# A change to a kernel

A Trainium2 kernel in raw Bass. Each change is traced through the code before it is run; then its result is given, and at the end why.

## The inputs

From the reference program:

~~~python
D_MODEL = 1024
BATCH = 1
SEQ = 2048
DEPTH = 1
DN_HEADS = 4
DN_HEAD_DIM = 128
DN_WIDTH = DN_HEADS * DN_HEAD_DIM
DN_CONV = 5
DN_CHUNK = 64
N_DIR = 2
SWA_Q_HEADS = 8
SWA_KV_HEADS = 2
SWA_HEAD_DIM = 64
SWA_WIDTH = SWA_Q_HEADS * SWA_HEAD_DIM
SWA_KV_WIDTH = SWA_KV_HEADS * SWA_HEAD_DIM
WINDOW = 128
BLOCK = 128
ROPE_THETA = 10000.0
EPS = 1e-6
MIX_WIDTH = DN_WIDTH + SWA_WIDTH
SPLITS = (DN_WIDTH, DN_WIDTH, DN_WIDTH, DN_WIDTH, N_DIR * DN_HEADS, N_DIR * DN_HEADS,
          SWA_WIDTH, SWA_KV_WIDTH, SWA_KV_WIDTH, SWA_WIDTH)
IN_WIDTH = 4 * DN_WIDTH + 2 * N_DIR * DN_HEADS + 2 * SWA_WIDTH + 2 * SWA_KV_WIDTH
CHUNK = 64
N_LEFT_CHUNKS = 8
BAND = (N_LEFT_CHUNKS + 1) * CHUNK
ATT_HEADS = 8
ATT_HEAD_DIM = 64
D_ATT = ATT_HEADS * ATT_HEAD_DIM
D_CONV = D_MODEL // 2
CONV_WIDTH = 3
MAX_REL = 128
N_REL = 2 * MAX_REL + 1
NEG_BIG = -1e30
IN_SIZES = (D_ATT, D_ATT, D_ATT, D_ATT, D_CONV, D_CONV, D_CONV, D_CONV, D_MODEL, D_MODEL)
IN_COLS = sum(IN_SIZES)
def setup_inputs(seed=0):
    out = dict(first_inputs(seed))
    for name, value in second_inputs(seed + 1).items():
        if name != "x":
            out[name + "_2"] = value
    return out
def setup_inputs(seed=0):
    import zlib
    import numpy as np
    out = dict(_drawn_inputs(seed))
    spreads = {}
    factors = {'norm_w': 3.812,
     'dn_out_norm_w': 19.309,
     'swa_q_norm_w': 8.0,
     'swa_k_norm_w': 8.0,
     'swa_sinks': 8.0,
     'rel_bias_2': 64.0,
     'conv_b_2': 64.0,
     'norm_g_2': 8.0,
     'w_att_out_2': 5.694}
    for name, (base, spread) in spreads.items():
        noise = np.random.default_rng([zlib.crc32(name.encode()), seed]).standard_normal(out[name].shape)
        drawn = base * np.exp(spread * noise) if base else spread * noise
        out[name] = __import__('jax').numpy.asarray(drawn.astype(out[name].dtype))
    for name, factor in factors.items():
        out[name] = (out[name] * factor).astype(out[name].dtype)
    return out
~~~

## The kernel

This version passes the check below. Parts that the changes do not touch are left out, as marked.

~~~python
from contextlib import ExitStack
import numpy as np
import concourse.bass as bass
from concourse import mybir
F32 = mybir.dt.float32
F32R = mybir.dt.float32r
I32 = mybir.dt.int32
ALU = mybir.AluOpType
ACT = mybir.ActivationFunctionType
AX_X = mybir.AxisListType.X
P = 128
SEQ = 2048
TILES = SEQ // P
DM = 1024
KT = DM // P
EPS = 1e-6
NCOL = 512
GROUPS = SEQ // NCOL
DN_HEADS = 4
DN_W = DN_HEADS * P
DN_TAPS = 5
DN_TILES = 3 * DN_W // P
GATES = 8
# ... lines 24 to 35 left out
START = 1
# ... lines 37 to 48 left out
    def sb(self, name, shape, dt=F32):
        return self.stack.enter_context(self.nc.sbuf_tensor(f"{self.name}_{name}", shape, dt))
    def ps(self, name, shape):
        return self.stack.enter_context(self.nc.psum_tensor(f"{self.name}_{name}", shape, F32))
    def sem(self, name):
        self.used.append(self.nc.alloc_semaphore(f"{self.name}_{name}"))
        engines = (self.nc.gpsimd, self.nc.scalar, self.nc.vector, self.nc.tensor, self.nc.sync)
        engines[len(self.used) % len(engines)].sem_inc(self.used[-1], START)
        return self.used[-1]
    def sems(self, name, n):
        return [self.sem(f"{name}{i}") for i in range(n)]
def split_products(nc, out, parts, first=True, last=True):
    n = len(parts)
    for i, (ah, al, bh, bl) in enumerate(parts):
        nc.tensor.matmul(out, ah, bh, start=(first and i == 0), stop=False)
        nc.tensor.matmul(out, ah, bl, start=False, stop=False)
        mm = nc.tensor.matmul(out, al, bh, start=False, stop=(last and i == n - 1))
    return mm
def of_pair(j, t):
    return 2 * j + t, t % 2, j + t // 2
def tile_pairs(eng, step, peel=1):
    H = TILES // 2
    with eng.Fori(0, H - peel) as j:
# ... lines 72 to 76 left out
def norm_transpose(nc, name, x, norm_row, consts, hi, lo):
    with Ctx(nc, name) as c:
# ... lines 79 to 85 left out
        w_in = c.sem("w_in")
# ... lines 87 to 94 left out
        hi_ready = c.sems("hi_ready", 4)
        lo_ready = c.sems("lo_ready", 4)
        block = c.stack.enter_context(nc.Block())
        N = TILES // 4
        def pairs(eng, step, first=lambda: None):
            first()
            with eng.Fori(0, N - 1) as j:
                for p in range(2):
                    step(j, p, True)
            for p in range(2):
                step(N - 1, p, p == 0)
# ... lines 106 to 108 left out
        def _(sp):
            for s in S:
                sp.dma_start(xb[s][:], x[s]).then_inc(x_in[s], 16)
                if s == 1:
                    sp.dma_start(wrow[:], norm_row.to_broadcast([P, DM])).then_inc(w_in, 16)
                    sp.dma_start(ident[:], consts[:, C_ID * P:(C_ID + 1) * P]).then_inc(const_in, 16)
            with sp.Fori(0, N - 1) as j:
# ... lines 116 to 120 left out
        def _(act):
            def roots(j, p):
                q = p % 2
                for e, (s, u, at) in enumerate(slots(j, p)):
                    act.wait_ge(x_in[s], 16 * u + 16 + START)
                    act.wait_ge(turned[s], u + START)
                    nc.scalar.activation(xs[s][:], xb[s][:], ACT.Square,
                                         accum_out=stat[q][:, 0, e:e + 1]).then_inc(sumsq[q], 1)
                act.wait_ge(var_ready[q], j + p // 2 + 1 + START)
                nc.scalar.activation(stat[q][:, 2, :], stat[q][:, 1, :], ACT.Sqrt).then_inc(rms_ready[q], 1)
            def step(j, p, more):
                if more:
                    roots(j, p + 1)
                for s, u, at in slots(j, p):
                    act.wait_ge(turned[s], u + 1 + START)
                    nc.scalar.copy(hi[:, :, bass.ds(at, P)], pt[s][:].rearrange("p (k t) -> p k t", k=KT)).then_inc(
                        hi_ready[s], 1)
            pairs(act, step, lambda: roots(0, 0))
        @block.vector
        def _(dve):
            def norms(j, p):
                q = p % 2
                u = j + p // 2
                dve.wait_ge(sumsq[q], 2 * u + 2 + START)
                nc.vector.tensor_scalar(stat[q][:, 1, :], stat[q][:, 0, :], 1.0 / DM, EPS, ALU.mult,
                                        ALU.add).then_inc(var_ready[q], 1)
                dve.wait_ge(rms_ready[q], u + 1 + START)
                nc.vector.reciprocal(stat[q][:, 3, :], stat[q][:, 2, :]).then_inc(rstd_ready[q], 1)
                dve.wait_ge(rstd_ready[q], u + 1 + START)
                for e, (s, u, at) in enumerate(slots(j, p)):
                    nc.vector.scalar_tensor_tensor(out=xs[s][:], in0=xb[s][:], scalar=stat[q][:, 3, e:e + 1],
                                                   in1=wrow[:], op0=ALU.mult, op1=ALU.mult).then_inc(xs_ready[s], 1)
            def step(j, p, more):
                if more:
                    norms(j, p + 1)
                for s, u, at in slots(j, p):
                    dve.wait_ge(hi_ready[s], u + 1 + START)
                    nc.vector.tensor_tensor(lo[:, :, bass.ds(at, P)], pt[s][:].rearrange("p (k t) -> p k t", k=KT),
                                            hi[:, :, bass.ds(at, P)].bitcast(F32), ALU.subtract).then_inc(
                                                lo_ready[s], 1)
            dve.wait_ge(w_in, 16 + START)
            pairs(dve, step, lambda: norms(0, 0))
        @block.tensor
        def _(pe):
            pe.wait_ge(const_in, 16 + START)
            with pe.Fori(0, N) as j:
                for s in S:
                    pe.wait_ge(xs_ready[s], j + 1 + START)
                    pe.wait_ge(lo_ready[s], j + START)
                    for k in range(KT):
                        at = slice(k * P, (k + 1) * P)
                        mm = nc.tensor.transpose(pt[s][:, at], xs[s][:, at], ident[:])
                    mm.then_inc(turned[s], 1)
def weight_tiles(c):
    raw = [c.sb(f"wraw{s}", [P, KT, P]) for s in range(2)]
    whi = [c.sb(f"whi{s}", [P, KT, P], F32R) for s in range(2)]
    wlo = [c.sb(f"wlo{s}", [P, KT, P], F32R) for s in range(2)]
    return raw, whi, wlo
def feature_tile(nc, out, whi, wlo, hi, lo):
    for g in range(GROUPS):
        at = slice(g * NCOL, (g + 1) * NCOL)
        mm = split_products(nc, out[:, at], [(whi[:, k, :], wlo[:, k, :], hi[:, k, at], lo[:, k, at])
                                             for k in range(KT)])
# ... lines 184 to 195 stand in the diff
        product = c.sems("product", 2)
        copied = c.sems("copied", 2)
        edges = c.sem("edges")
# ... lines 199 to 277 stand in the diff
        whi = c.sb("whi", [P, KT, width], F32R)
        wlo = c.sb("wlo", [P, KT, width], F32R)
        ob = [c.sb(f"ob{s}", [P, width]) for s in range(2)]
        pp = [c.ps(f"pp{s}", [P, NCOL]) for s in range(2)]
        w_in = c.sems("w_in", 4)
        hi_ready = c.sems("hi_ready", 4)
        lo_ready = c.sems("lo_ready", 4)
        product = c.sems("product", 2)
        copied = c.sems("copied", 2)
        stored = c.sems("stored", 2)
        block = c.stack.enter_context(nc.Block())
        H = TILES // 2
        pieces = [slice(a * KT // 4, (a + 1) * KT // 4) for a in range(4)]
        @block.sync
        def _(sp):
            def store(g, t):
                sp.wait_ge(copied[t % 2], g * H + t // 2 + 1 + START)
                sp.dma_start(out[t, :, bass.ds(g * width, width)], ob[t % 2][:]).then_inc(stored[t % 2], 16)
            def step(g, more):
                if more:
                    for a, ks in enumerate(pieces):
                        sp.wait_ge(lo_ready[a], g + 1 + START)
                        sp.dma_start(raw[:, ks, :], w_groups[g + 1][:, ks, :]).then_inc(w_in[a], 16)
                for t in range(TILES):
                    store(g, t)
            for a, ks in enumerate(pieces):
                sp.dma_start(raw[:, ks, :], w_groups[0][:, ks, :]).then_inc(w_in[a], 16)
            if n_groups > 1:
                with sp.Fori(0, n_groups - 1) as g:
                    step(g, True)
            step(n_groups - 1, False)
            for s in range(2):
                sp.wait_ge(stored[s], 16 * H * n_groups + START)
        @block.scalar
        def _(act):
            with act.Fori(0, n_groups) as g:
                for s in range(2):
                    act.wait_ge(product[s], g * H + START)
                for a, ks in enumerate(pieces):
                    act.wait_ge(w_in[a], 16 * g + 16 + START)
                    nc.scalar.copy(whi[:, ks, :], raw[:, ks, :]).then_inc(hi_ready[a], 1)
                for t in range(TILES):
                    s = t % 2
                    act.wait_ge(product[s], g * H + t // 2 + 1 + START)
                    act.wait_ge(stored[s], g * (16 * H) + 16 * (t // 2) + START)
                    nc.scalar.activation(ob[s][:], pp[s][:, 0:width], func).then_inc(copied[s], 1)
        @block.vector
        def _(dve):
            with dve.Fori(0, n_groups) as g:
                for a, ks in enumerate(pieces):
                    dve.wait_ge(hi_ready[a], g + 1 + START)
                    nc.vector.tensor_tensor(wlo[:, ks, :], raw[:, ks, :], whi[:, ks, :].bitcast(F32),
                                            ALU.subtract).then_inc(lo_ready[a], 1)
        @block.tensor
        def _(pe):
            with pe.Fori(0, n_groups) as g:
                for t in range(TILES):
                    s = t % 2
                    at = slice(t * P, (t + 1) * P)
                    pe.wait_ge(copied[s], g * H + t // 2 + START)
                    for a, ks in enumerate(pieces):
                        if t == 0:
                            pe.wait_ge(lo_ready[a], g + 1 + START)
                        mm = split_products(nc, pp[s][:, 0:width],
                                            [(hi[:, k, at], lo[:, k, at], whi[:, k, :], wlo[:, k, :])
                                             for k in range(ks.start, ks.stop)], first=(a == 0), last=(a == 3))
                    mm.then_inc(product[s], 1)
def rows_prepare(nc, w_groups, hi, lo, rows, consts, qkv, pack):
    WR = ROW_GROUP
# ... lines 347 to 350 left out
    with Ctx(nc, "rp") as c:
        S = range(2)
        raw = [c.sb(f"wraw{s}", [P, 2, WR]) for s in S]
        whi = c.sb("whi", [P, KT, WR], F32R)
        wlo = c.sb("wlo", [P, KT, WR], F32R)
# ... lines 356 to 363 left out
        pp = [c.ps(f"pp{s}", [P, NCOL]) for s in S]
# ... lines 365 to 370 left out
        w_in = c.sems("w_in", 2)
        hi_ready = c.sems("hi_ready", 2)
        lo_ready = c.sems("lo_ready", 2)
        product = c.sems("product", 2)
        copied = c.sems("copied", 2)
# ... lines 376 to 395 left out
        def pieces(a):
            return slice(2 * a, 2 * a + 2)
        @block.sync
        def _(sp):
            def load_w(n):
                s = n % 2
                if n >= 2:
                    sp.wait_ge(lo_ready[s], n // 2 + START)
                sp.dma_start(raw[s][:], w_groups[n // 4][:, pieces(n % 4), :]).then_inc(w_in[s], 16)
# ... lines 405 to 422 left out
            def store_rows(u):
                s = u % 2
                g, t = divmod(u, TILES)
                sp.wait_ge(copied[s], u // 2 + 1 + START)
# ... lines 427 to 459 left out
        def _(pe):
# ... lines 461 to 471 left out
            def turn_fm(v):
# ... lines 473 to 475 left out
                for h in S:
                    at = slice(h * P, (h + 1) * P)
# ... lines 478 to 480 left out
            def unit(u, part):
                s = u % 2
                g, t = divmod(u, TILES)
                at = slice(t * P, (t + 1) * P)
                if part == 0:
                    pe.wait_ge(copied[s], u // 2 + START)
                for a in range(2 * part, 2 * part + 2):
                    if t == 0:
                        pe.wait_ge(lo_ready[a % 2], 2 * g + a // 2 + 1 + START)
                    mm = split_products(nc, pp[s][:, 0:WR], [(hi[:, k, at], lo[:, k, at], whi[:, k, :], wlo[:, k, :])
                                                             for k in range(2 * a, 2 * a + 2)],
                                        first=(a == 0), last=(a == 3))
                if part == 1:
                    mm.then_inc(product[s], 1)
            def gram(v):
# ... lines 496 to 499 left out
                for h in S:
                    at = slice(h * P, (h + 1) * P)
# ... lines 502 to 514 left out
        def _(act):
            def split_hi(n):
                s = n % 2
                act.wait_ge(w_in[s], 16 * (n // 2) + 16 + START)
                nc.scalar.copy(whi[:, pieces(n % 4), :], raw[s][:]).then_inc(hi_ready[s], 1)
            def front(v):
# ... lines 521 to 524 left out
                nc.scalar.copy(out[v % 2][:, 2, :], v_p[:, 0:2, :].rearrange("p h t -> p (h t)")).then_inc(v_copied, 1)
# ... lines 526 to 528 left out
            def evict(u):
                s = u % 2
                act.wait_ge(product[s], u // 2 + 1 + START)
                act.wait_ge(rows_stored[s], 16 * (u // 2) + START)
                nc.scalar.copy(ob[s][:], pp[s][:, 0:WR]).then_inc(copied[s], 1)
            split_hi(0)
            split_hi(1)
            front(0)
            split_hi(2)
            root(0)
            split_hi(3)
            for v in range(HALVES):
                s = v % 2
                if v == TILES:
                    evict(v - 1)
                    for n in range(4, 8):
                        split_hi(n)
# ... lines 546 to 553 left out
                nc.scalar.copy(out[s][:, 3:5, :], fm_p[:].rearrange("p (a h) t -> p a (h t)", a=2)).then_inc(fm_copied, 1)
                act.wait_ge(gram_done, v + 1 + START)
                nc.scalar.copy(out[s][:, 6, :], kk_p[:, 0:2, :].rearrange("p h t -> p (h t)")).then_inc(kk_copied, 1)
            evict(UNITS - 1)
        @block.vector
        def _(dve):
            def split_lo(n):
                s = n % 2
                dve.wait_ge(hi_ready[s], n // 2 + 1 + START)
                nc.vector.tensor_tensor(wlo[:, pieces(n % 4), :], raw[s][:], whi[:, pieces(n % 4), :].bitcast(F32),
                                        ALU.subtract).then_inc(lo_ready[s], 1)
            def front(v):
# ... lines 566 to 569 left out
                nc.vector.tensor_scalar(norm[:, 0, :], norm[:, 3, :], EPS, None, ALU.add).then_inc(eps_added, 1)
# ... lines 571 to 582 left out
            split_lo(0)
            split_lo(1)
            front(0)
            split_lo(2)
            split_lo(3)
            dve.wait_ge(const_in, 32 + START)
            for v in range(HALVES):
                s = v % 2
                if v == TILES:
                    for n in range(4, 8):
                        split_lo(n)
# ... lines 594 to 605 left out
def delta_gates(nc, consts, rows, dt_bias, a_log, gates):
    N = TILES * GATES
    with Ctx(nc, "dg") as c:
# ... lines 609 to 625 left out
        sums = c.ps("sums", [P, 2, NCOL])
# ... lines 627 to 630 left out
        stored = c.sem("stored")
# ... lines 632 to 648 left out
        def _(act):
# ... lines 650 to 659 left out
            for d in range(2):
                nc.scalar.activation(pk[:, d, :, GA + G_EREST, :], rest[:, :, 4 * d:4 * d + 4], ACT.Exp)
                act_ins = nc.scalar.activation(
                    pk[:, d, :, GA + G_ETOT, :],
                    sums[:, 1, 0:N].rearrange("p (t g) -> p t g", g=GATES)[:, :, 4 * d:4 * d + 4], ACT.Exp)
                act_ins.then_inc(act_step, 1)
            nc.scalar.copy(pk[:, 0, :, G_CUM, :], cum[:, :, 0:4])
            nc.scalar.copy(pk[:, 1, :, G_CUM, :], cum[:, :, 4:8]).then_inc(act_step, 1)
        @block.vector
        def _(dve):
            bc = [P, TILES, GATES]
            dve.wait_ge(loaded, 80 + START)
            nc.vector.tensor_tensor(x[:], logits[:, :, GATES:2 * GATES], bias[:].unsqueeze(1).to_broadcast(bc),
                                    ALU.add).then_inc(dve_step, 1)
# ... lines 674 to 678 left out
            nc.vector.tensor_scalar(e[:], e[:], 1.0, None, ALU.add).then_inc(dve_step, 1)
            dve.wait_ge(act_step, 4 + START)
            nc.vector.scalar_tensor_tensor(out=soft[:], in0=x[:], scalar=0.0, in1=ln[:], op0=ALU.max,
                                           op1=ALU.add).then_inc(dve_step, 1)
# ... lines 683 to 688 left out
            nc.vector.tensor_copy(cum[:].rearrange("p t g -> p (t g)"), sums[:, 0, 0:N]).then_inc(dve_step, 1)
            dve.wait_ge(dve_step, 8 + START)
            nc.vector.tensor_tensor(rest[:].rearrange("p t g -> p (t g)"), sums[:, 1, 0:N],
                                    cum[:].rearrange("p t g -> p (t g)"), ALU.subtract).then_inc(dve_step, 1)
            dve.wait_ge(act_step, 5 + START)
            for d in range(2):
                at = slice(4 * d, 4 * d + 4)
# ... lines 696 to 701 left out
        def _(pe):
            pe.wait_ge(dve_step, 7 + START)
            cums = sums[:, 0, 0:N].rearrange("p (t g) -> p t g", g=GATES)
            for d in range(2):
                at = slice(4 * d, 4 * d + 4)
                nc.tensor.matmul(cums[:, :, at], tri[:, d, :], g[:, :, at], start=True, stop=True).then_inc(pe_step, 1)
            nc.tensor.matmul(sums[:, 1, 0:N], tri[:, 2, :], g[:].rearrange("p t g -> p (t g)"), start=True,
                             stop=True).then_inc(pe_step, 1)
def delta_scan(nc, consts, z_masks, t1_masks, pack, gates, o):
# ... lines 711 to 716 left out
    at_half = [slice(g * HP, (g + 1) * HP) for g in B]
    cols = [slice(h * P, (h + 1) * P) for h in range(4)]
    with Ctx(nc, "ds") as c:
# ... lines 720 to 778 left out
        stored = c.sems("stored", 2)
# ... lines 780 to 812 left out
            def step(j, b, more):
                i = 2 * j + b
                if more > 2:
                    for d in D:
                        sp.wait_ge(m_done[d], i + 3 + START)
                        load_early(i + 3, d)
                for d in D:
                    sp.wait_ge(o_copied[d], i + 1 + START)
                    sp.dma_start(o[d, tile_of(d, i)], ob[d][:]).then_inc(stored[d], 16)
                    if more > 1:
                        sp.wait_ge(state_done[d], i + 1 + START)
                        load_pack(i + 2, b, d)
# ... lines 825 to 865 left out
            def step(j, b, more):
                i = 2 * j + b
                if more:
                    for d in D:
                        intra(i + 1, j + b, 1 - b, d)
                    for d in D:
                        gate_q(i + 1, 1 - b, d)
                    for d in D:
                        gate_v(i + 1, j + b, 1 - b, d)
                    for d in D:
                        gate_k(i + 1, 1 - b, d)
# ... lines 877 to 889 left out
        def _(dve):
            def lower(i, b, d):
                dve.wait_ge(decay_done[d], i + 1 + START)
                for h in range(4):
                    ins = nc.vector.scalar_tensor_tensor(out=neg_m[d][b][:, h, :], in0=kk[d][:, cols[h]],
# ... lines 895 to 919 left out
            def state_term(i, b, d):
# ... lines 921 to 923 left out
                for h in range(4):
                    ins = nc.vector.scalar_tensor_tensor(
                        out=vd[d][:, h, :], in0=ps[d][:, 2, cols[h]], scalar=gb[d][b][:, G_NBETAE, h:h + 1],
                        in1=vb[d][:, h, :], op0=ALU.mult, op1=ALU.add)
                ins.then_inc(vd_done[d], 1)
            def next_state(i, b, d):
                dve.wait_ge(kv_done[d], i + 1 + START)
                for h in range(4):
                    ins = nc.vector.scalar_tensor_tensor(out=state[d][:, h, :], in0=state[d][:, h, :],
                                                         scalar=gb[d][b][:, G_ETOT, h:h + 1],
                                                         in1=ps[d][:, 2, cols[h]], op0=ALU.mult, op1=ALU.add)
# ... lines 935 to 982 left out
        def _(act):
            def differences(i, d, pair):
# ... lines 985 to 988 left out
                for h in (2 * pair, 2 * pair + 1):
                    ins = nc.scalar.activation(dec[d][:, h, :], ps[d][:, 3, cols[h]], ACT.Abs, scale=-1.0,
# ... lines 991 to 998 left out
            def copy_u1(k, d):
                act.wait_ge(u1_turned[d], k + 1 + START)
                act.wait_ge(uf_copied[d], k + START)
                nc.scalar.copy(u[d][:], ps[d][:, 1, 0:4 * HP].rearrange("p (h t) -> p h t", h=4)).then_inc(
                    u_copied[d], 1)
            def copy_t(k, n, d):
# ... lines 1005 to 1007 left out
                if n == 1:
                    nc.scalar.copy(tt[d][:], turned).then_inc(t_copied[d], 1)
                else:
                    nc.scalar.copy(half(tt[d][rows], LEVELS[n], d), half(turned, LEVELS[n], d)).then_inc(t_copied[d], 1)
# ... lines 1012 to 1019 left out
            def copy_vnew(i, d):
                act.wait_ge(vnew_done[d], i + 1 + START)
                act.wait_ge(o_done[d], i + START)
                nc.scalar.copy(vnew[d][:], heads(ps[d][:, 2, :])).then_inc(vnew_copied[d], 1)
            def copy_o(i, d):
                act.wait_ge(o_done[d], i + 1 + START)
                act.wait_ge(stored[d], 16 * i + START)
                nc.scalar.copy(ob[d][:], ps[d][:, 3, :]).then_inc(o_copied[d], 1)
# ... lines 1028 to 1242 left out
def gates_rope(nc, w_tiles, hi, lo, gate_out, consts, rows, norm_row, cos, sin, out):
# ... lines 1244 to 1249 left out
    with Ctx(nc, "gr") as c:
        S = range(2)
        raw = c.sb("wraw", [P, KT, P])
        whi = [c.sb(f"whi{s}", [P, KT, P], F32R) for s in S]
        wlo = [c.sb(f"wlo{s}", [P, KT, P], F32R) for s in S]
# ... lines 1255 to 1267 left out
        pp = [c.ps(f"pp{s}", [P, NCOL]) for s in S]
        pt = [c.ps(f"pt{s}", [P, 1024]) for s in S]
        const_in = c.sem("const_in")
        w_in = c.sem("w_in")
        hi_ready = c.sems("hi_ready", 2)
        lo_ready = c.sems("lo_ready", 2)
        product = c.sems("product", 2)
        copied = c.sems("copied", 2)
        stored = c.sems("stored", 2)
# ... lines 1277 to 1295 left out
        def _(sp):
# ... lines 1297 to 1310 left out
            def load_w(n):
                sp.dma_start(raw[:], w_tiles[n]).then_inc(w_in, 16)
            def store(u):
                s = u % 2
                sp.wait_ge(copied[s], u // 2 + 1 + START)
                sp.dma_start(gate_out[u // 4, :, (u % 4) * NCOL:(u % 4 + 1) * NCOL], ob[s][:]).then_inc(stored[s], 16)
# ... lines 1317 to 1327 left out
            sp.wait_ge(lo_ready[0], 1 + START)
            load_w(1)
            for p in range(PAIRS):
# ... lines 1331 to 1336 left out
                if p % 2 == 0 and p // 2 + 2 < 4:
                    sp.wait_ge(lo_ready[(p // 2 + 1) % 2], (p // 2 + 1) // 2 + 1 + START)
# ... lines 1339 to 1376 left out
        def _(dve):
            def split_lo(n):
                s = n % 2
                dve.wait_ge(hi_ready[s], n // 2 + 1 + START)
                nc.vector.tensor_tensor(wlo[s][:], raw[:], whi[s][:].bitcast(F32), ALU.subtract).then_inc(lo_ready[s], 1)
# ... lines 1382 to 1391 left out
            def add_eps(p):
# ... lines 1393 to 1395 left out
                nc.vector.tensor_scalar(st[s][:, 1], st[s][:, 0], 1.0 / HD, EPS, ALU.mult, ALU.add).then_inc(
# ... lines 1397 to 1401 left out
            def rotate(t):
# ... lines 1403 to 1416 left out
                nc.vector.tensor_tensor(xc[:], xc[:], xr[s][:], ALU.add).then_inc(added[s], 1)
# ... lines 1418 to 1446 left out
        def _(act):
            def split_hi(n):
                s = n % 2
                act.wait_ge(w_in, 16 * n + 16 + START)
                if n >= 2:
                    for e in S:
                        act.wait_ge(product[e], 2 * (n - 1) + START)
                nc.scalar.copy(whi[s][:], raw[:]).then_inc(hi_ready[s], 1)
            def evict(u):
                s = u % 2
                act.wait_ge(product[s], u // 2 + 1 + START)
                act.wait_ge(stored[s], 16 * (u // 2) + START)
                nc.scalar.activation(ob[s][:], pp[s][:], ACT.Silu).then_inc(copied[s], 1)
# ... lines 1460 to 1468 left out
            def copy_turned(t):
# ... lines 1470 to 1472 left out
                nc.scalar.copy(yt[:].rearrange("p a t -> p (a t)"), pt[s][:, 0:5 * P]).then_inc(turn_copied[s], 1)
# ... lines 1474 to 1499 left out
        def _(pe):
            def unit(u):
# ... lines 1502 to 1504 left out
                if g == 0:
                    pe.wait_ge(lo_ready[n % 2], n // 2 + 1 + START)
                pe.wait_ge(copied[s], u // 2 + START)
                split_products(nc, pp[s][:], [(whi[n % 2][:, k, :], wlo[n % 2][:, k, :], hi[:, k, at], lo[:, k, at])
                                              for k in range(KT)]).then_inc(product[s], 1)
# ... lines 1510 to 1524 left out
def attention(nc, name, consts, load_tile, n_kt, bias_of, bias_shape, load_bias, sink_rows, lanes, shapes, span, out,
# ... lines 1526 to 1531 left out
    G = range(2)
    PAIRS = 4
    with Ctx(nc, name) as c:
# ... lines 1535 to 1578 left out
        stored = c.sems("stored", 2)
# ... lines 1580 to 1705 left out
        def _(dve):
# ... lines 1707 to 1711 left out
            def denominators(now, half):
# ... lines 1713 to 1716 left out
                if sinks:
                    dve.wait_ge(sink_exp[half], t + 1 + START)
                    nc.vector.tensor_tensor(den[s][:, 0, at], den[s][:, 0, at], den[s][:, 2, at], ALU.add).then_inc(
# ... lines 1720 to 1736 left out
            def sink_minus_max(now, half):
# ... lines 1738 to 1741 left out
                nc.vector.tensor_tensor(den[s][:, 1, at], nmx[s][:, at], sink[:, 0, at], ALU.add).then_inc(
# ... lines 1743 to 1783 left out
        def _(act):
# ... lines 1785 to 1795 left out
            def copy_turned(now, m, g):
# ... lines 1797 to 1800 left out
                nc.scalar.copy(prt[m % 2][g][:, 0:n * P], t_ps[:, 0:n * P]).then_inc(pt_copied[g], 1)
# ... lines 1802 to 1806 left out
            def copy_spread(now, half):
                t, u, s, lo, n, b0 = now
                act.wait_ge(spread_done[half], t + 1 + START)
                nc.scalar.copy(rd[half][:], o_ps[half][:, 2:4, :]).then_inc(rd_copied[half], 1)
# ... lines 1811 to 1841 left out
def mix_output(nc, consts, delta_o, norm_row, sw_fm, gate_rows, gate_fm, raw, x, out):
    W = DN_W
    with Ctx(nc, "mo") as c:
# ... lines 1845 to 1847 left out
        whi = c.sb("whi", [P, KT, DM], F32R)
        wlo = c.sb("wlo", [P, KT, DM], F32R)
# ... lines 1850 to 1860 left out
        pp = [c.ps(f"pp{s}", [P, DM]) for s in S]
# ... lines 1862 to 1881 left out
            def step(j, t, follow):
                i, s, u = of_pair(j, t)
                sp.wait_ge(m["added"][s], u + 1 + START)
                sp.dma_start(out[i], xin[s][:]).then_inc(m["stored"][s], 16)
                if follow > 1:
                    sp.wait_ge(m["stored"][s], 16 * u + 16 + START)
                    sp.wait_ge(const_in, 32 + START)
                    load_x(sp, j, t + 2)
# ... lines 1890 to 1899 left out
        def _(pool):
            with pool.Fori(0, H) as j:
                for s in S:
                    pool.wait_ge(m["rows_in"][s], 80 * j + 80 + START)
                    nc.gpsimd.tensor_tensor(of[s][:, 0, :], of[s][:, 0, :], of[s][:, 1, :], ALU.add).then_inc(
# ... lines 1905 to 1910 left out
        def _(dve):
            def rows(j, t):
# ... lines 1913 to 1918 left out
                nc.vector.tensor_scalar(st[s][:, 1, :], st[s][:, 0, :], 1.0 / P, EPS, ALU.mult, ALU.add).then_inc(
# ... lines 1920 to 1933 left out
            def split_lo(j, t):
                i, s, u = of_pair(j, t)
                dve.wait_ge(m["hi_ready"][s], u + 1 + START)
                nc.vector.tensor_tensor(mlo[s][:, 0:4, :], pt[s][:].rearrange("p (k t) -> p k t", k=4),
                                        mhi[s][:, 0:4, :].bitcast(F32), ALU.subtract)
                nc.vector.tensor_tensor(mlo[s][:, 4:8, :], sw[s][:], mhi[s][:, 4:8, :].bitcast(F32),
                                        ALU.subtract).then_inc(m["lo_ready"][s], 1)
            def step(j, t, follow):
                i, s, u = of_pair(j, t)
                if follow > 0:
                    split_lo(j, t + 1)
                if follow > 1:
                    rows(j, t + 2)
                dve.wait_ge(m["product"][s], u + 1 + START)
                dve.wait_ge(m["x_in"][s], 16 * u + 16 + START)
                nc.vector.tensor_tensor(xin[s][:], pp[s][:], xin[s][:], ALU.add).then_inc(m["added"][s], 1)
# ... lines 1950 to 1960 left out
        def _(act):
# ... lines 1962 to 1965 left out
            def split_hi(j, t):
                i, s, u = of_pair(j, t)
                act.wait_ge(m["turned"][s], u + 1 + START)
                act.wait_ge(m["product"][s], u + START)
                nc.scalar.copy(mhi[s][:, 0:4, :], pt[s][:].rearrange("p (k t) -> p k t", k=4))
                act.wait_ge(m["sw_gated"][s], u + 1 + START)
                nc.scalar.copy(mhi[s][:, 4:8, :], sw[s][:]).then_inc(m["hi_ready"][s], 1)
            def step(j, t, follow):
                i, s, u = of_pair(j, t)
                if follow > 0:
                    split_hi(j, t + 1)
                if follow > 2:
                    act.wait_ge(m["lo_ready"][1 - s], u + s + 1 + START)
                    act.wait_ge(const_in, 32 + START)
                    load_rows(act, j, t + 3)
                if follow > 1:
                    root(j, t + 2)
            for a in range(4):
                at = slice(a * KT // 4, (a + 1) * KT // 4)
                nc.scalar.copy(whi[:, at, :], raw[:, at, :]).then_inc(whi_ready[a], 1)
            root(0, 0)
            split_hi(0, 0)
            act.wait_ge(m["lo_ready"][0], 1 + START)
# ... lines 1989 to 1992 left out
        def _(pe):
            def turn(j, t):
                i, s, u = of_pair(j, t)
                pe.wait_ge(m["gated"][s], u + 1 + START)
                pe.wait_ge(m["lo_ready"][s], u + START)
# ... lines 1998 to 2000 left out
            def step(j, t, follow):
                i, s, u = of_pair(j, t)
                if follow > 0:
                    turn(j, t + 1)
                pe.wait_ge(m["lo_ready"][s], u + 1 + START)
                pe.wait_ge(m["added"][s], u + START)
                for a in (0, NCOL):
                    mm = split_products(nc, pp[s][:, a:a + NCOL],
                                        [(mhi[s][:, k, :], mlo[s][:, k, :], whi[:, k, a:a + NCOL],
                                          wlo[:, k, a:a + NCOL]) for k in range(KT)])
                mm.then_inc(m["product"][s], 1)
# ... lines 2012 to 2016 left out
def project_features(nc, name, w_tiles, n_tiles, hi, lo, out, func):
    with Ctx(nc, name) as c:
        raw, whi, wlo = weight_tiles(c)
        S = range(2)
        ob = [c.sb(f"ob{s}", [P, SEQ]) for s in S]
        pp = [c.ps(f"pp{s}", [P, SEQ]) for s in S]
        w_in = c.sems("w_in", 2)
        hi_ready = c.sems("hi_ready", 2)
        lo_ready = c.sems("lo_ready", 2)
        product = c.sems("product", 2)
        copied = c.sems("copied", 2)
        stored = c.sems("stored", 2)
        block = c.stack.enter_context(nc.Block())
        N = n_tiles // 2
        @block.sync
        def _(sp):
            def step(j, more):
                for s in S:
                    if more:
                        sp.wait_ge(lo_ready[s], j + 1 + START)
                        sp.dma_start(raw[s][:], w_tiles[2 * j + (2 + s)]).then_inc(w_in[s], 16)
                for s in S:
                    sp.wait_ge(copied[s], j + 1 + START)
                    sp.dma_start(out[2 * j + s], ob[s][:]).then_inc(stored[s], 16)
# ... lines 2041 to 2048 left out
        def _(act):
            def split_hi(j, s):
                act.wait_ge(w_in[s], 16 * j + 16 + START)
                nc.scalar.copy(whi[s][:], raw[s][:]).then_inc(hi_ready[s], 1)
            def step(j, more):
                for s in S:
                    act.wait_ge(product[s], j + 1 + START)
                    if more:
                        split_hi(j + 1, s)
                    act.wait_ge(stored[s], 16 * j + START)
                    nc.scalar.activation(ob[s][:], pp[s][:], func).then_inc(copied[s], 1)
# ... lines 2060 to 2078 left out
def project_gated_conv(nc, w_tiles, conv_w, hi, lo, out):
    PAD = 2
    with Ctx(nc, "gc") as c:
        raw, whi, wlo = weight_tiles(c)
# ... lines 2083 to 2086 left out
        acc = c.sb("acc", [P, SEQ])
        sz = c.sb("sz", [P, SEQ])
        pp = [c.ps(f"pp{s}", [P, SEQ]) for s in S]
        cw_in = c.sem("cw_in")
        edge = c.sem("edge")
        w_in = c.sems("w_in", 2)
        hi_ready = c.sems("hi_ready", 2)
        lo_ready = c.sems("lo_ready", 2)
        product = c.sems("product", 2)
# ... lines 2096 to 2101 left out
        stored = c.sem("stored")
        block = c.stack.enter_context(nc.Block())
        N = 4
# ... lines 2105 to 2109 left out
            def step(i, more):
                for q in range(4):
                    s = q % 2
                    if more or q < 2:
                        sp.wait_ge(lo_ready[s], 2 * i + q // 2 + 1 + START)
                        sp.wait_ge(cw_in, 16 + START)
                        sp.dma_start(raw[s][:], w_tiles[4 * i + (2 + q)]).then_inc(w_in[s], 16)
                sp.wait_ge(y_done, i + 1 + START)
                sp.dma_start(out[i], acc[:]).then_inc(stored, 16)
# ... lines 2119 to 2123 left out
        def _(act):
            def split_hi(n, s):
                act.wait_ge(w_in[s], 16 * n + 16 + START)
                nc.scalar.copy(whi[s][:], raw[s][:]).then_inc(hi_ready[s], 1)
# ... lines 2128 to 2148 left out
        def _(dve):
            def split_lo(n, s):
                dve.wait_ge(hi_ready[s], n + 1 + START)
                nc.vector.tensor_tensor(wlo[s][:], raw[s][:], whi[s][:].bitcast(F32),
                                        ALU.subtract).then_inc(lo_ready[s], 1)
# ... lines 2154 to 2197 left out
def merge_branches(nc, att_fm, z_fm, yconv, w_att, w_conv, sig, out):
    K4 = 4
    with Ctx(nc, "mb") as c:
        S = range(2)
        G = range(GROUPS)
# ... lines 2203 to 2206 left out
        raw = c.sb("raw", [P, 2 * K4, P])
        whi = [c.sb(f"whi{s}", [P, 2 * K4, P], F32R) for s in S]
        wlo = [c.sb(f"wlo{s}", [P, 2 * K4, P], F32R) for s in S]
# ... lines 2210 to 2221 left out
        w_in = c.sem("w_in")
# ... lines 2223 to 2230 left out
        stored = c.sem("stored")
        block = c.stack.enter_context(nc.Block())
        cols = [slice(g * NCOL, (g + 1) * NCOL) for g in G]
# ... lines 2234 to 2242 left out
            def step(i, more):
                if more:
                    sp.wait_ge(w_lo, i + 1 + START)
                    sp.wait_ge(c_lo, GROUPS + START)
                    load_w(sp, i + 1)
                sp.wait_ge(m_done, i + 1 + START)
                sp.wait_ge(c_lo, GROUPS + START)
                sp.dma_start(out[i], yb[:]).then_inc(stored, 16)
                if more:
                    load_sig(sp, i + 1)
# ... lines 2253 to 2293 left out
            def step(i, s, more):
                if more:
                    split_wlo(i + 1, 1 - s)
                dve.wait_ge(prod_a, i + 1 + START)
                dve.wait_ge(sig_in, 32 * i + 32 + START)
                nc.vector.tensor_tensor(ya[:], pa[:], sg[:, 0, :], ALU.mult).then_inc(a_done, 1)
                dve.wait_ge(prod_c, i + 1 + START)
                dve.wait_ge(stored, 16 * i + START)
                nc.vector.tensor_tensor(yb[:], pc[:], sg[:, 1, :], ALU.mult).then_inc(c_done, 1)
                dve.wait_ge(a_done, i + 1 + START)
                dve.wait_ge(c_done, i + 1 + START)
                nc.vector.tensor_tensor(yb[:], ya[:], yb[:], ALU.add).then_inc(m_done, 1)
# ... lines 2306 to 2341 left out
def final_output(nc, m_fm, w_out, x, norm_row, out):
    with Ctx(nc, "fo") as c:
        S = range(2)
        wrow = c.sb("wrow", [P, DM])
        raw = c.sb("raw", [P, KT, DM])
        whi = c.sb("whi", [P, KT, DM], F32R)
        wlo = c.sb("wlo", [P, KT, DM], F32R)
# ... lines 2349 to 2355 left out
        pp = [c.ps(f"pp{s}", [P, DM]) for s in S]
        const_in = c.sem("const_in")
        w_in = c.sems("w_in", 4)
# ... lines 2359 to 2397 left out
        def _(act):
            def split_hi(j, t):
                i, s, u = of_pair(j, t)
                act.wait_ge(m["m_in"][s], 16 * u + 16 + START)
                act.wait_ge(m["product"][s], u + START)
                nc.scalar.copy(mhi[s][:], mt[s][:]).then_inc(m["hi_ready"][s], 1)
            def step(j, t, follow):
                i, s, u = of_pair(j, t)
                if follow > 0:
                    split_hi(j, t + 1)
                act.wait_ge(m["added"][s], u + 1 + START)
                act.wait_ge(m["stored"][s], 16 * u + START)
                nc.scalar.activation(y[s][:], total[s][:], ACT.Square, accum_out=st[s][:, 0:1]).then_inc(
                    m["squared"][s], 1)
                act.wait_ge(m["eps_added"][s], u + 1 + START)
                nc.scalar.activation(st[s][:, 2:3], st[s][:, 1:2], ACT.Sqrt).then_inc(m["rooted"][s], 1)
# ... lines 2414 to 2420 left out
        def _(dve):
            def split_lo(j, t):
                i, s, u = of_pair(j, t)
                dve.wait_ge(m["hi_ready"][s], u + 1 + START)
                nc.vector.tensor_tensor(mlo[s][:], mt[s][:], mhi[s][:].bitcast(F32),
                                        ALU.subtract).then_inc(m["lo_ready"][s], 1)
# ... lines 2427 to 2451 left out
            def step(j, t, follow):
                i, s, u = of_pair(j, t)
                pe.wait_ge(m["lo_ready"][s], u + 1 + START)
                pe.wait_ge(m["added"][s], u + START)
                for a in (0, NCOL):
                    mm = split_products(nc, pp[s][:, a:a + NCOL],
                                        [(mhi[s][:, k, :], mlo[s][:, k, :], whi[:, k, a:a + NCOL],
                                          wlo[:, k, a:a + NCOL]) for k in range(KT)])
                mm.then_inc(m["product"][s], 1)
# ... lines 2461 to 2473 left out
def build(nc, d, out, scratch, stage=lambda name: True):
# ... lines 2475 to 2483 left out
    if stage("dense1"):
        with nc.sbuf_tensor("h_hi", [P, KT, SEQ], F32R) as hi, nc.sbuf_tensor("h_lo", [P, KT, SEQ], F32R) as lo:
# ... lines 2486 to 2496 left out
    with nc.sbuf_tensor("w_out1", [P, KT, DM], F32) as w_out1:
# ... lines 2498 to 2508 left out
    if stage("dense2"):
        with nc.sbuf_tensor("h2_hi", [P, KT, SEQ], F32R) as hi, nc.sbuf_tensor("h2_lo", [P, KT, SEQ], F32R) as lo:
# ... lines 2511 to 2524 left out
        at = bass.ds(t * P, P)
# ... lines 2526 to 2534 left out
        at = bass.ds(t * P, P)
# ... lines 2536 to 2623 left out
~~~

## The check

Each version is built for the chip and then run in the instruction-level simulator with its race detector on. The run must end, and the outputs must be finite and agree with the reference within bounds. A version can fail by a data race, a semaphore race, a deadlock, NaN or inf, wrong values, a read of memory that it has not written, or a refusal by the build. The simulator fills memory that was never written with NaN and refuses most reads of bytes that still belong to an earlier tile.

## Change 1, to the kernel above

~~~diff
--- before.py
+++ after.py
@@ -184,12 +184,14 @@
     return mm
 def project_conv(nc, w_tiles, conv_w, hi, lo, out):
     PAD = DN_TAPS // 2
+    LAST = DN_TILES - 1
     with Ctx(nc, "pc") as c:
         raw, whi, wlo = weight_tiles(c)
-        taps = [c.sb(f"taps{s}", [P, DN_TAPS]) for s in range(2)]
+        taps = c.sb("taps", [P, DN_TILES, DN_TAPS])
         pre = [c.sb(f"pre{s}", [P, SEQ + 2 * PAD]) for s in range(2)]
         acc = [c.sb(f"acc{s}", [P, SEQ]) for s in range(2)]
         pp = [c.ps(f"pp{s}", [P, SEQ]) for s in range(2)]
+        taps_in = c.sem("taps_in")
         w_in = c.sems("w_in", 2)
         hi_ready = c.sems("hi_ready", 2)
         lo_ready = c.sems("lo_ready", 2)
@@ -199,79 +201,107 @@
         tap_done = c.sems("tap_done", 2)
         silu_done = c.sems("silu_done", 2)
         stored = c.sems("stored", 2)
+        piece_product = c.sem("piece_product")
+        piece_copied = c.sem("piece_copied")
+        piece_tap = c.sem("piece_tap")
+        piece_silu = c.sem("piece_silu")
         block = c.stack.enter_context(nc.Block())
-        N = DN_TILES // 2
+        cols = [slice(g * NCOL, (g + 1) * NCOL) for g in range(GROUPS)]
+        ends = [NCOL * (g + 1) - PAD for g in range(GROUPS - 1)] + [SEQ]
+        pieces = [slice(a, b) for a, b in zip([0] + ends[:-1], ends)]
         @block.sync
         def _(sp):
-            def load(j, s):
-                sp.dma_start(raw[s][:], w_tiles[2 * j + s]).then_inc(w_in[s], 16)
-                sp.dma_start(taps[s][:], conv_w[2 * j + s]).then_inc(w_in[s], 16)
-            def step(j, more):
-                for s in range(2):
-                    sp.wait_ge(silu_done[s], j + 1 + START)
-                    sp.dma_start(out[2 * j + s], acc[s][:]).then_inc(stored[s], 16)
-                    if more:
-                        load(j + 1, s)
-            for s in range(2):
-                load(0, s)
-            with sp.Fori(0, N - 1) as j:
-                step(j, True)
-            step(N - 1, False)
-            for s in range(2):
-                sp.wait_ge(stored[s], 16 * N + START)
+            def load(n):
+                s = n % 2
+                if n >= 2:
+                    sp.wait_ge(lo_ready[s], n // 2 + START)
+                sp.dma_start(raw[s][:], w_tiles[n]).then_inc(w_in[s], 16)
+            load(0)
+            load(1)
+            sp.dma_start(taps[:], conv_w.rearrange("n p t -> p n t")).then_inc(taps_in, 16)
+            load(2)
+            for n in range(LAST):
+                s = n % 2
+                if n + 3 <= LAST:
+                    load(n + 3)
+                sp.wait_ge(silu_done[s], n // 2 + 1 + START)
+                sp.dma_start(out[n], acc[s][:]).then_inc(stored[s], 16)
+            for g, at in enumerate(pieces):
+                sp.wait_ge(piece_silu, g + 1 + START)
+                sp.dma_start(out[LAST][:, at], acc[LAST % 2][:, at]).then_inc(stored[LAST % 2], 16)
+            sp.wait_ge(stored[0], 16 * (DN_TILES // 2) + START)
+            sp.wait_ge(stored[1], 16 * (DN_TILES // 2 - 1 + GROUPS) + START)
         @block.scalar
         def _(act):
-            def split_hi(j, s):
-                act.wait_ge(w_in[s], 32 * j + 32 + START)
+            def split_hi(n):
+                s = n % 2
+                act.wait_ge(w_in[s], 16 * (n // 2) + 16 + START)
                 nc.scalar.copy(whi[s][:], raw[s][:]).then_inc(hi_ready[s], 1)
-            def step(j, more):
-                for s in range(2):
-                    act.wait_ge(product[s], j + 1 + START)
-                    nc.scalar.copy(pre[s][:, PAD:PAD + SEQ], pp[s][:]).then_inc(copied[s], 1)
-                    act.wait_ge(tap_done[s], j * DN_TAPS + DN_TAPS + START)
-                    nc.scalar.activation(acc[s][:], acc[s][:], ACT.Silu).then_inc(silu_done[s], 1)
-                    if more:
-                        split_hi(j + 1, s)
-            for s in range(2):
-                split_hi(0, s)
-            with act.Fori(0, N - 1) as j:
-                step(j, True)
-            step(N - 1, False)
+            for n in range(2):
+                split_hi(n)
+            for n in range(LAST):
+                s = n % 2
+                act.wait_ge(product[s], n // 2 + 1 + START)
+                if n + 2 <= LAST:
+                    split_hi(n + 2)
+                nc.scalar.copy(pre[s][:, PAD:PAD + SEQ], pp[s][:]).then_inc(copied[s], 1)
+                act.wait_ge(tap_done[s], (n // 2 + 1) * DN_TAPS + START)
+                nc.scalar.activation(acc[s][:], acc[s][:], ACT.Silu).then_inc(silu_done[s], 1)
+            s = LAST % 2
+            for g in range(GROUPS + 1):
+                if g < GROUPS:
+                    act.wait_ge(piece_product, g + 1 + START)
+                    nc.scalar.copy(pre[s][:, PAD + g * NCOL:PAD + (g + 1) * NCOL], pp[s][:, cols[g]]).then_inc(piece_copied, 1)
+                if g > 0:
+                    act.wait_ge(piece_tap, g * DN_TAPS + START)
+                    nc.scalar.activation(acc[s][:, pieces[g - 1]], acc[s][:, pieces[g - 1]], ACT.Silu).then_inc(piece_silu, 1)
         @block.vector
         def _(dve):
-            def split_lo(j, s):
-                dve.wait_ge(hi_ready[s], j + 1 + START)
+            def split_lo(n):
+                s = n % 2
+                dve.wait_ge(hi_ready[s], n // 2 + 1 + START)
                 nc.vector.tensor_tensor(wlo[s][:], raw[s][:], whi[s][:].bitcast(F32),
                                         ALU.subtract).then_inc(lo_ready[s], 1)
-            def step(j, more):
-                for s in range(2):
-                    dve.wait_ge(copied[s], j + 1 + START)
-                    dve.wait_ge(stored[s], 16 * j + START)
-                    nc.vector.tensor_scalar(acc[s][:], pre[s][:, 0:SEQ], taps[s][:, 0:1], None,
-                                            ALU.mult).then_inc(tap_done[s], 1)
-                    for t in range(1, DN_TAPS):
-                        dve.wait_ge(tap_done[s], j * DN_TAPS + t + START)
-                        nc.vector.scalar_tensor_tensor(
-                            out=acc[s][:], in0=pre[s][:, t:t + SEQ], scalar=taps[s][:, t:t + 1],
-                            in1=acc[s][:], op0=ALU.mult, op1=ALU.add).then_inc(tap_done[s], 1)
-                    if more:
-                        split_lo(j + 1, s)
+            def convolve(n, at, sem, base):
+                s = n % 2
+                nc.vector.tensor_scalar(acc[s][:, at], pre[s][:, at], taps[:, n, 0:1], None, ALU.mult).then_inc(sem, 1)
+                for t in range(1, DN_TAPS):
+                    dve.wait_ge(sem, base + t + START)
+                    nc.vector.scalar_tensor_tensor(out=acc[s][:, at], in0=pre[s][:, at.start + t:at.stop + t],
+                                                   scalar=taps[:, n, t:t + 1], in1=acc[s][:, at], op0=ALU.mult,
+                                                   op1=ALU.add).then_inc(sem, 1)
             for s in range(2):
                 nc.vector.memset(pre[s][:, 0:PAD], 0.0).then_inc(edges, 1)
                 nc.vector.memset(pre[s][:, PAD + SEQ:SEQ + 2 * PAD], 0.0).then_inc(edges, 1)
+            for n in range(2):
+                split_lo(n)
             dve.wait_ge(edges, 4 + START)
-            for s in range(2):
-                split_lo(0, s)
-            with dve.Fori(0, N - 1) as j:
-                step(j, True)
-            step(N - 1, False)
+            dve.wait_ge(taps_in, 16 + START)
+            for n in range(LAST):
+                s = n % 2
+                if n + 2 <= LAST:
+                    split_lo(n + 2)
+                dve.wait_ge(copied[s], n // 2 + 1 + START)
+                dve.wait_ge(stored[s], 16 * (n // 2) + START)
+                convolve(n, slice(0, SEQ), tap_done[s], (n // 2) * DN_TAPS)
+            s = LAST % 2
+            dve.wait_ge(stored[s], 16 * (LAST // 2) + START)
+            for g, at in enumerate(pieces):
+                dve.wait_ge(piece_copied, g + 1 + START)
+                convolve(LAST, at, piece_tap, g * DN_TAPS)
         @block.tensor
         def _(pe):
-            with pe.Fori(0, N) as j:
-                for s in range(2):
-                    pe.wait_ge(lo_ready[s], j + 1 + START)
-                    pe.wait_ge(copied[s], j + START)
-                    feature_tile(nc, pp[s], whi[s], wlo[s], hi, lo).then_inc(product[s], 1)
+            for n in range(LAST):
+                s = n % 2
+                pe.wait_ge(lo_ready[s], n // 2 + 1 + START)
+                pe.wait_ge(copied[s], n // 2 + START)
+                feature_tile(nc, pp[s], whi[s], wlo[s], hi, lo).then_inc(product[s], 1)
+            s = LAST % 2
+            pe.wait_ge(lo_ready[s], LAST // 2 + 1 + START)
+            pe.wait_ge(copied[s], LAST // 2 + START)
+            for at in cols:
+                split_products(nc, pp[s][:, at], [(whi[s][:, k, :], wlo[s][:, k, :], hi[:, k, at], lo[:, k, at])
+                                                  for k in range(KT)]).then_inc(piece_product, 1)
 def project_rows(nc, name, w_groups, n_groups, width, hi, lo, out, func=ACT.Copy):
     with Ctx(nc, name) as c:
         raw = c.sb("wraw", [P, KT, width])
~~~

### Trace

1. The diff, hunk by hunk.
 - `LAST = DN_TILES - 1`. `taps` becomes one tile `[P, DN_TILES, DN_TAPS]` with the new semaphore `taps_in`.
 - New semaphores `piece_product`, `piece_copied`, `piece_tap`, `piece_silu`; new slice lists `cols`, `ends`, `pieces`.
 - sync: loads are unrolled over n and gated on `lo_ready`. The last tile is stored in four pieces, and the final counts change.
 - scalar: `split_hi(n + 2)` moves ahead of the copy to `pre`. The last tile is copied and activated in pieces.
 - vector: `split_lo(n + 2)` moves ahead of the taps, and `convolve` takes a column range and a semaphore.
 - tensor: unrolled; the last tile increments once per 512 columns.

2. Constants. DN_TILES = 3*512/128 = 12, so LAST = 11 and s = 1 for it. `ends` = 510, 1022, 1534, 2048. `pieces` = 0:510, 510:1022, 1022:1534, 1534:2048. They cover 0:2048 with no overlap.

3. Taps. `sp.dma_start(taps[:], conv_w.rearrange("n p t -> p n t"))` is the only writer. The old `conv_w[2 * j + s]` filled `[P, DN_TAPS]`, so `conv_w` is [12, 128, 5] and the view is [128, 12, 5], equal to the tile. The last dim stays a contiguous run of 5. The SBUF side takes partitions from dim 0, and the rearrangement is on the DRAM side. DVE waits `taps_in` for 16 + START, the full count of the one DMA, before the first `convolve`. The operand `taps[:, n, t:t + 1]` is [P, 1] and legal as a per-partition scalar. Growth is 200 bytes per partition.

4. Is `raw[s]` overwritten while still read? load(2) waits `lo_ready[0]` >= 1 + START, which is split_lo(0); that waited on split_hi(0), so both readers are done. In the loop, n=0 loads tile 3 on `lo_ready[1]` >= 1; n=4 loads tile 7 on `lo_ready[1]` >= 3 (tiles 1, 3, 5); n=8 loads tile 11 on `lo_ready[1]` >= 5 (through tile 9). For n=9 and n=10 nothing is loaded. `w_in[s]` now carries one 16 per tile, and `split_hi(n)` asks for 16*(n//2)+16: tile 11 asks 96, from tiles 1, 3, ..., 11. No two loads on one `w_in[s]` are in flight together, because the later one sits behind `lo_ready`, which itself follows the earlier wait.

5. Are `whi[s]` and `wlo[s]` overwritten under the PE? `split_hi(n + 2)` follows `act.wait_ge(product[s], n // 2 + 1 + START)`, and the increment is attached to the last matmul of tile n. The Trainium skill's TensorE page says matmuls start and complete in program order, so all of tile n's reads are over. `split_lo(n + 2)` waits `hi_ready[s]` for that later copy, which inherits the same order. The last such split is n=9, for tile 11: `product[1]` >= 5, from tiles 1 to 9. The earlier split_lo read of `whi` precedes the PE through `lo_ready`. Nothing is left open here.

6. Could the moved splits close a cycle? At n=0 ACT waits product 0, then `w_in[0]` 32 for tile 2. load(2) needs only split_lo(0), done before the loops. DVE at n=0 waits hi of tile 2, issued before ACT's copy; then `copied[0]` 1. ACT then waits five taps, and SP stores.
 At n=4, ACT needs tile 6, loaded in SP's trip 3 after store(2) and `lo_ready[0]` >= 3. That is split_lo(4), done in DVE trip 2. Store(2) needs ACT's silu of trip 2. Both are earlier trips.
 At n=9, tile 11 was loaded in SP trip 8, after store(7) and split_lo(9) of DVE trip 7. At n=10 no split is left. Each dependency goes back to an earlier point, so there is no cycle.

7. `pre`, `pp` and `acc` for whole tiles. PE tile n waits `copied[s]` >= n//2, so the copy of n-2 has emptied the banks. ACT's copy of tile n into `pre[s]` follows its own earlier wait on `tap_done[s]` for tile n-2's five taps. DVE waits `stored[s]` 16*(n//2): n=2 asks 16, n=10 asks 80, matching 1 and 5 earlier stores. In `convolve`, base is 5*(n//2), and tap t waits base + t, so each read of `acc` follows the completed previous tap. The `edges` wait now follows the first two split_lo calls but still precedes any read of `pre`.

8. Last tile on PE. It asks `lo_ready[1]` >= 6 (split_lo(11), DVE trip 9) and `copied[1]` >= 5 (tiles 1 to 9); both are reached. Each `cols` slice is 512 fp32, one 2 KiB bank, and `start` is set on its first matmul. ACT reads bank g after `piece_product` g + 1 while PE may write bank g + 1. The Trainium skill's PSUM page says different banks run clean and that `first_mm` clears only its own bank. Two 8 KiB tiles fill the 8 banks as before.

9. Do the piece boundaries read `pre` too early? After ACT's copy g, `pre[1]` holds indices up to 2 + 512(g+1): 514, 1026, 1538, 2050. Taps of piece g read up to stop + 4: 514, 1026, 1538, 2052. The first three meet exactly; the last two columns of piece 3 come from the memset edge. ACT's copy g + 1 starts at 514, where piece 0's reads end, so concurrent access is disjoint. Piece 1 starts reading at 510, written by copy 0. The two-column shift closes the halo suspicion.

10. Last-tile `acc[1]`. DVE waits `stored[1]` >= 80, tiles 1, 3, 5, 7, 9. Could piece stores satisfy that count early? They need `piece_silu`, which needs `piece_tap`, issued after this wait, so no. Piece g's taps wait 5g + t. ACT's silu of piece g-1 waits 5g, all taps of pieces 0 to g-1: 5, 10, 15, 20. Meanwhile DVE writes only later columns. At g=4 ACT runs only the silu. ACT's copy g never waits on taps beyond piece g-2, so the interleave cannot block.

11. Piece stores. SP waits `piece_silu` g + 1 and writes distinct columns of `out[11]`. Four DMAs share `stored[1]` in flight, but the only later wait is the total, 16*(6-1+4) = 144 = 5 whole stores plus 4 pieces. The skill's warning about shared semaphores concerns intermediate counts; at the full total all have landed. `stored[0]` asks 96 for tiles 0, 2, ..., 10.

12. Weighing. The lines that start and clear a context's semaphores are left out; the new ones are made by the same `c.sem`. SBUF is about 184 KiB here (`hi`/`lo` 128, weights 24, `pre`/`acc` 32), under the 208 KiB usable. The riskiest new access is the tap read of `pre[1]` beside ACT's next piece copy; it is closed by `ends` at `NCOL * (g + 1) - PAD` with the wait on `piece_copied`. No fault was found, so the forecast is that the version passes.

Verdict before the run: it passes the check (chance of passing: 93 in 100).

### Result

The version failed with a semaphore race.

~~~text
SemaphoreRace: DVE (I-733) waits for semaphore $119 pc_piece_copied >= 2, which can be met by Pool (I-431) (incremented it to 1), Activation (I-563) (incremented it to 2) and also by Activation (I-563) (incremented it to 2), Activation (I-565) (incremented it to 3): on hardware the wait may pass after either.
~~~

## Trying a fix

The message says DVE's `piece_copied` >= 2, piece 0's wait, is meant to count Pool's start increment and ACT's copy 0 (I-563), but copies 0 and 1 (I-563, I-565) also make 2 without Pool. `c.sem` rotates the starting engine; `piece_copied`, the context's likely twentieth semaphore, falls to Pool. ACT's copy 1 waits only `piece_product`, so it is ordered neither after DVE's wait nor after Pool's increment. The change's added semaphore and run-ahead copies set this off; whole-tile copies are held back by `tap_done`. ACT must see the start before copy 0. Holding copies for the taps would cost the overlap. By the same count, `piece_product` starts on SP, ahead of the tile loads; `piece_tap` on ACT and `piece_silu` on DVE, ahead of their `piece_copied` and `piece_tap` chains.

~~~diff
--- before.py
+++ after.py
@@ -249,4 +249,5 @@
                 nc.scalar.activation(acc[s][:], acc[s][:], ACT.Silu).then_inc(silu_done[s], 1)
             s = LAST % 2
+            act.wait_ge(piece_copied, START)
             for g in range(GROUPS + 1):
                 if g < GROUPS:
~~~

All ACT increments of `piece_copied` now follow Pool's start increment, and the copies already follow one another on ACT, so an uncounted copy comes after everything that DVE's wait counted. The new wait asks only for START, which depends on nothing in this block, so it adds no cycle; no count or space total changes. The remaining risk is a second fault hidden by the first, most likely around the piece semaphores or the left-out clearing of them. Chance of passing: 90 in 100.

The patched version passed the check.

The run confirms that the added wait on START suffices, and that `piece_product`, `piece_tap` and `piece_silu` needed no mending; the patched version was not run on a chip. It cures the race by real order: ACT sees the start value before its first piece copy. It holds ACT for that increment alone and gives up no part of the change. The try's "ACT must see the start before copy 0" asks more than the rule does: to see it before copy 1, the first copy that piece 0's wait does not count, would be enough. The "likely twentieth" place of `piece_copied` assumes the left-out start of the `Ctx` list.

## Why change 1 failed

An increment that a wait for at least a count does not count is safe when it is ordered after that wait, or after every increment that the wait counted, the start value's included. Whole-tile `copied[s]` had the first kind of order, through `tap_done[s]`.

Likely only the checker objects: either set holds the copy that DVE needs. The Trainium skill's PSUM page calls ScalarE's queue strict FIFO, so a second copy counted before the first is not expected.

The trace in hindsight. Step 9 went wrong by omission. It saw that "ACT's copy g + 1" runs beside DVE's taps and asked only whether the columns were disjoint. It did not ask which increments could meet `dve.wait_ge(piece_copied, g + 1 + START)`. Step 10 did ask that kind of question, but only of `stored[1]`. Step 8 left the same question open for `piece_product`, where the order does exist: its start increment is on SP, ahead of the loads that PE's products need.

Step 12 is also false in part: it says the lines that start a context's semaphores are left out, yet `engines[len(self.used) % len(engines)].sem_inc(self.used[-1], START)` is printed, with the rotating engine. It also took the tap read as closed by the wait on `piece_copied`, with the question of what could meet that wait still unasked. Asking for each piece semaphore which engine posts START, and whether the producer is ordered after it, would have singled out `piece_copied`. The recounts of `w_in` and `lo_ready` in step 4, of `stored` in step 11 and of the piece bounds in steps 2 and 9 hold.

To carry over. For each wait for at least a count, as when a change splits one unit into pieces counted on a single semaphore, list every increment, the start value's included. Then check that each increment that the wait does not count is ordered either after the wait or after all the increments that it counts, the start value's too. Disjoint data does not settle that check.
